# A change to a kernel

A Trainium2 kernel in raw Bass. Each change is traced through the code before it is run; then its result is given, and at the end why.

## The inputs

From the reference program:

~~~python
D_MODEL = 1024
BATCH = 1
SEQ = 256
DEPTH = 1
DEC_BATCH = 8
DEC_SEQ = 1
PAST_LEN = 1024
PAGE_SIZE = 128
SSD_EXPAND = 2
D_INNER = SSD_EXPAND * D_MODEL
SSD_HEAD_DIM = 64
SSD_HEADS = D_INNER // SSD_HEAD_DIM
SSD_GROUPS = 8
SSD_HEADS_PER_GROUP = SSD_HEADS // SSD_GROUPS
D_STATE = 128
CONV_W = 4
CONV_DIM = D_INNER + 2 * SSD_GROUPS * D_STATE
SSD_CHUNK = 128
ATT_HEADS = 16
ATT_HEAD_DIM = 64
ATT_WIDTH = ATT_HEADS * ATT_HEAD_DIM
KV_HEADS = 4
KV_REP = ATT_HEADS // KV_HEADS
IDX_HEADS = 8
IDX_DIM = 64
TOPK_KEYS_MAX = 256
Q_BLOCK = 128
NUM_BUCKETS = 32
MAX_DISTANCE = 128
PEER_HEADS = 8
PEER_N_KEYS = 128
PEER_EXPERTS = PEER_N_KEYS * PEER_N_KEYS
PEER_KEY_DIM = 256
PEER_HALF = PEER_KEY_DIM // 2
PEER_TOPK = 16
PEER_BLOCK = 128
EPS = 1e-6
IN_SPLITS = (D_INNER, CONV_DIM, SSD_HEADS,
             ATT_WIDTH, KV_HEADS * ATT_HEAD_DIM, KV_HEADS * ATT_HEAD_DIM,
             IDX_HEADS * IDX_DIM, IDX_DIM, IDX_HEADS,
             D_MODEL, D_MODEL)
~~~

The reference program's inputs, by name, type and shape:

~~~text
x_prompt: float32 [1, 256, 1024]
x_sample: float32 [8, 1, 1024]
cache_k: float32 [1, 80, 128, 4, 64]
cache_v: float32 [1, 80, 128, 4, 64]
cache_idx_k: float32 [1, 80, 128, 64]
state_ssm: float32 [1, 8, 32, 64, 128]
state_conv: float32 [1, 8, 3, 4096]
page_table: int32 [8, 8]
rel_bias: float32 [32, 16]
norm1_g: float32 [1, 1024]
w_in: float32 [1, 1024, 10344]
conv_w: float32 [1, 4, 4096]
conv_b: float32 [1, 4096]
dt_bias: float32 [1, 32]
a_log: float32 [1, 32]
d_skip: float32 [1, 32]
ssd_norm_g: float32 [1, 2048]
q_norm_g: float32 [1, 64]
k_norm_g: float32 [1, 64]
w_branch_a: float32 [1, 2048, 1024]
w_branch_b: float32 [1, 1024, 1024]
w_out: float32 [1, 1024, 1024]
norm2_g: float32 [1, 1024]
peer_wq: float32 [1, 1024, 2048]
peer_keys: float32 [1, 2, 8, 128, 128]
peer_u: float32 [1, 16384, 1024]
peer_v: float32 [1, 16384, 1024]
~~~

## The kernel

This version passes the check below. Parts that the changes do not touch are left out, as marked.

~~~python
from contextlib import ExitStack
import concourse.bass as bass
from concourse import mybir
import numpy as np
ALU = mybir.AluOpType
ACT = mybir.ActivationFunctionType
AX = mybir.AxisListType
F32 = mybir.dt.float32
I32 = mybir.dt.int32
U32 = mybir.dt.uint32
P = 128
D_MODEL, D_INNER, CONV_DIM = 1024, 2048, 4096
KD = D_MODEL // P
KI = D_INNER // P
KC = CONV_DIM // P
TP, TS = 256, 8
T = TP + TS
# ... lines 18 to 21 left out
HEADS, KVH, REP, HD = 16, 4, 4, 64
IH = 8
SSDH, GROUPS, NST = 32, 8, 128
# ... lines 25 to 29 left out
PH, PK, TOPK = 8, 128, 16
# ... lines 31 to 43 left out
WSLOTS, BANKS = 4, 2
IK_FIRST = 44
C_ID, C_ONES, C_J, C_TRI, C_BLK, C_NEGT, C_SELLO, C_SELHI, C_END = (P * i for i in range(9))
CX_N = 256
BIAS_N = 384
def tensors(nc, ctx, **shapes):
    return [ctx.enter_context(nc.sbuf_tensor(n, [s[0], *s[1:]], F32)) for n, s in shapes.items()]
# ... lines 51 to 55 left out
def signals(nc, ctx, prefix=""):
# ... lines 57 to 61 left out
    def sem(name):
        made.append(nc.alloc_semaphore(prefix + name))
        return made[-1]
    return sem
def norm_in(nc, k):
    with ExitStack() as ctx:
        sem = signals(nc, ctx)
        xsq, g1, rms = tensors(nc, ctx, n1_xsq=(P, KD, T), n1_g=(P, KD), n1_rms=(P, T))
        ps = ctx.enter_context(nc.psum_tensor("n1_ps", [P, 512], F32))
        x_loaded, c_loaded, squared, summed, rooted, inverted, done = (sem(n) for n in (
# ... lines 72 to 114 left out
        sem = signals(nc, ctx, "pi_")
# ... lines 116 to 193 left out
        sem = signals(nc, ctx, "lg_")
        self.w_loaded = [sem(f"w{s}") for s in range(self.SLOTS)]
        self.multiplied, self.evacuated = sem("mm"), sem("evac")
# ... lines 197 to 223 left out
def project_attention(nc, k):
    with ExitStack() as ctx:
        sem = signals(nc, ctx, "pr_")
# ... lines 227 to 239 left out
        def _(pe):
            for n in range(WSLOTS):
                pj.multiply(pe, n)
            with pe.Fori(1, N_ATT // WSLOTS) as i:
                for s in range(WSLOTS):
                    pe.wait_ge(pj.w_loaded[s], (i + 1) * 16)
                    pe.wait_ge(pj.evacuated, i * WSLOTS + s - BANKS + 1)
# ... lines 247 to 249 left out
                    mm.then_inc(pj.multiplied, 1)
            pj.multiply(pe, N_ATT)
        @block.scalar
        def _(act):
# ... lines 254 to 256 left out
            with act.Fori(0, N_ATT // WSLOTS) as i:
                for s in range(WSLOTS):
                    act.wait_ge(pj.multiplied, i * WSLOTS + s + 1)
                    act.activation(k.att[:, bass.ds(i * WSLOTS + s, 1), :], pj.ps[:, s % BANKS:s % BANKS + 1, 0:T],
                                   ACT.Copy).then_inc(pj.evacuated, 1)
            act.wait_ge(pj.multiplied, N_ATT + 1)
            act.activation(k.misc[:], pj.ps[:, N_ATT % BANKS, 0:T], ACT.Copy).then_inc(pj.evacuated, 1)
            act.wait_ge(pj.evacuated, N_ATT + 1)
# ... lines 265 to 271 left out
def prepare_attention(nc, k, tiles):
    with ExitStack() as ctx:
        sem = signals(nc, ctx)
        sq, rms, gqk, table, rel = tensors(nc, ctx, pa_sq=(P, 2, T), pa_rms=(P, 2, T), pa_g=(P, 2),
# ... lines 276 to 288 left out
        def _(sp):
# ... lines 290 to 303 left out
            sp.wait_ge(normed, NQ + NK)
# ... lines 305 to 309 left out
        def _(act):
            def square(n):
                if n >= 2:
                    act.wait_ge(summed, n - 1)
                act.activation(sq[:, n % 2], k.att[:, n, :], ACT.Square).then_inc(squared, 1)
            square(0)
            square(1)
            for n in range(NQ + NK):
                act.wait_ge(summed, n + 1)
                if n >= 2:
                    act.wait_ge(normed, n - 1)
                if n < NQ:
                    act.activation(rms[:, n % 2], ps[:, n % 2, 0:T], ACT.Sqrt, bias=k.eps64).then_inc(rooted, 1)
                else:
                    act.activation(rms[:, n % 2], ps[:, n % 2, 0:T], ACT.Sqrt, scale=1.0 / HD,
                                   bias=k.eps).then_inc(rooted, 1)
# ... lines 326 to 330 left out
        def _(pe):
# ... lines 332 to 339 left out
            for n in range(NQ + NK):
                pe.wait_ge(squared, n + 1)
                if n >= 2:
                    pe.wait_ge(rooted, n - 1)
                pe.matmul(ps[:, n % 2, 0:T], k.block, sq[:, n % 2], start=True, stop=True).then_inc(summed, 1)
# ... lines 345 to 347 left out
        def _(dve):
# ... lines 349 to 357 left out
            for n in range(NQ + NK):
                dve.wait_ge(rooted, n + 1)
                dve.reciprocal(rms[:, n % 2], rms[:, n % 2]).then_inc(inverted, 1)
                dve.wait_ge(inverted, n + 1)
                g = gqk[:, 0:1] if n < NQ else gqk[:, 1:2]
                dve.scalar_tensor_tensor(out=k.att[:, n, :], in0=k.att[:, n, :], scalar=g, in1=rms[:, n % 2],
                                         op0=ALU.mult, op1=ALU.mult).then_inc(normed, 1)
                for tile in share[n]:
                    k.proj.convolve(dve, tile)
            dve.wait_ge(normed, NQ + NK)
# ... lines 368 to 372 left out
def choose_prompt(nc, k, tiles):
    TAIL = 4
    with ExitStack() as ctx:
        sem = signals(nc, ctx)
# ... lines 377 to 380 left out
        weighed, multiplied, rectified, added, cut, found, replaced, masked, final = (sem("cp_" + n) for n in (
# ... lines 382 to 391 left out
        def _(pe):
            for n, (i, h) in enumerate(steps):
# ... lines 394 to 396 left out
                pe.matmul(ps[:, n % 4, 0:width(i)], k.att[half, IQ0 + h // 2, i * P:(i + 1) * P],
                          k.ikd[half, 0:width(i)], start=True, stop=True).then_inc(multiplied, 1)
# ... lines 399 to 403 left out
        def _(act):
            for n, (i, h) in enumerate(steps):
                act.wait_ge(multiplied, n + 1)
                if n >= 4:
                    act.wait_ge(added, n - 3)
                act.activation(r[:, n % 4, 0:width(i)], ps[:, n % 4, 0:width(i)], ACT.Relu,
                               scale=HD ** -0.5).then_inc(rectified, 1)
# ... lines 411 to 415 left out
        def _(dve):
            dve.tensor_scalar(iw[:], k.mnat[:, :, IW_P:IW_P + IH], IH ** -0.5, None, ALU.mult).then_inc(weighed, 1)
            dve.wait_ge(weighed, 1)
            for n, (i, h) in enumerate(steps):
                dve.wait_ge(rectified, n + 1)
                s = score[:, i, 0:width(i)]
                if h == 0:
                    dve.tensor_scalar(s, r[:, n % 4, 0:width(i)], iw[:, i, h:h + 1], None, ALU.mult
                                      ).then_inc(added, 1)
                else:
                    dve.wait_ge(added, n)
                    dve.scalar_tensor_tensor(out=s, in0=r[:, n % 4, 0:width(i)], scalar=iw[:, i, h:h + 1], in1=s,
                                             op0=ALU.mult, op1=ALU.add).then_inc(added, 1)
# ... lines 429 to 441 left out
            for i in range(2):
                dve.wait_ge(replaced, SEL_P // 4 - 1 + i)
                dve.tensor_scalar(k.negp[:, i, 0:width(i)], score[:, i, 0:width(i)], LOW, NEG,
                                  ALU.not_equal, ALU.mult).then_inc(masked, 1)
# ... lines 446 to 448 left out
        def _(pool):
            for tile in tiles:
                k.proj.tails(pool, tile)
            for i in range(2):
                pool.wait_ge(added, IH * (i + 1))
# ... lines 454 to 462 left out
def score_sample(nc, k):
    with ExitStack() as ctx:
        sem = signals(nc, ctx, "cs_")
# ... lines 466 to 471 left out
        cleared, spread, diag, weighed, turned, copied, scored, rectified, summed, read = (sem(n) for n in (
# ... lines 473 to 476 left out
        def _(pe):
# ... lines 478 to 483 left out
            def scores(b):
                pe.wait_ge(copied, b + 1)
                for half in range(2):
                    rows = slice(half * HD, half * HD + HD)
                    mm = pe.matmul(ps[0:TS * IH, half, :], iqd[rows, b, :], ikt[rows, b % 2, :],
                                   start=b == 0, stop=b == TS - 1)
                mm = pe.matmul(ps[0:TS * IH, 2, 0:1], iqd[0:HD, b, :], k.misc[0:HD, TP + b:TP + b + 1],
                               start=b == 0, stop=b == TS - 1)
                mm.then_inc(scored, 1)
# ... lines 493 to 507 left out
            mm.then_inc(summed, 1)
        @block.scalar
        def _(act):
            for b in range(TS):
                act.wait_ge(turned, b + 1)
                if b >= 2:
                    act.wait_ge(scored, b - 1)
                act.activation(ikt[:, b % 2, :], tr[:, b % 2, :], ACT.Copy).then_inc(copied, 1)
            act.wait_ge(scored, TS)
# ... lines 517 to 519 left out
            act.activation(r[:, PAST:NKS], ps[0:TS * IH, 2, 0:1], ACT.Relu, scale=HD ** -0.5).then_inc(rectified, 1)
        @block.vector
        def _(dve):
# ... lines 523 to 528 left out
            dve.tensor_scalar(wsel[:], small[0:TS * IH, 128:128 + TS], IH ** -0.5, None, ALU.mult).then_inc(weighed, 1)
            dve.wait_ge(weighed, 1)
            dve.tensor_tensor(wsel[:], wsel[:], k.own_ih, ALU.mult).then_inc(weighed, 1)
            dve.wait_ge(summed, 1)
# ... lines 533 to 536 left out
def attend_prompt(nc, k, tiles):
    NL, NPR, LAG_T, LAG_O = 3, 4, 2, 3
    with ExitStack() as ctx:
        sem = signals(nc, ctx)
# ... lines 541 to 544 left out
        logits, maxed, negated, expd, inverted, normed, turned, copied, mixed, out = (sem("ap_" + n) for n in (
            "logit", "max", "neg", "exp", "inv", "norm", "turn", "copy", "mix", "out"))
        top, = tensors(nc, ctx, cs_top=(TS, 8))
        found, replaced, masked = (sem("cs_" + n) for n in ("max", "rep", "mask"))
# ... lines 549 to 567 left out
        def _(pe):
            for m in range(N + LAG_O):
# ... lines 570 to 580 left out
                if 0 <= n < N:
                    i = steps[n][0]
                    pe.wait_ge(normed, n + 1)
# ... lines 584 to 601 left out
        def _(dve):
            for m in range(N + 1):
                if m < N:
# ... lines 605 to 609 left out
                    if m >= NPR:
                        dve.wait_ge(normed, m - NPR + 1)
# ... lines 612 to 615 left out
                    dve.tensor_scalar(s[:, 1:2], s[:, 0:1], -1.0, None, ALU.mult).then_inc(negated, 1)
                if m >= 1:
# ... lines 618 to 621 left out
                    dve.reciprocal(s[:, 3:4], s[:, 2:3]).then_inc(inverted, 1)
                    dve.wait_ge(inverted, n + 1)
                    dve.tensor_scalar(pr[:, n % NPR, 0:w], pr[:, n % NPR, 0:w], s[:, 3:4], None, ALU.mult
                                      ).then_inc(normed, 1)
# ... lines 626 to 634 left out
            dve.tensor_scalar(k.negs[:], k.negs[:], LOW, NEG, ALU.not_equal, ALU.mult).then_inc(masked, 1)
# ... lines 636 to 663 left out
def time_steps(nc, k, tiles):
    NP_, ALL = 2 * SSDH, 2 * SSDH + TS
    with ExitStack() as ctx:
        sem = signals(nc, ctx)
        bias, alog, x, a, e, u, l, seg, both = tensors(nc, ctx, **{"ts_" + n: (P, ALL) for n in "bias alog x a e u l".split()},
# ... lines 669 to 677 left out
        def _(sp):
            sp.dma_start(bias[:], k.d_dtb[:]).then_inc(c_loaded, 16)
# ... lines 680 to 685 left out
        def _(dve):
# ... lines 687 to 691 left out
            dve.tensor_tensor(x[rows, NP_:ALL], k.misc[rows, TP:T], bias[rows, NP_:ALL], ALU.add).then_inc(step_v, 1)
# ... lines 693 to 698 left out
            dve.reciprocal(e[:], u[:]).then_inc(step_v, 1)
            dve.wait_ge(step_v, 4)
            dve.tensor_tensor(e[:], a[:], e[:], ALU.mult).then_inc(step_v, 1)
# ... lines 702 to 713 left out
            dve.tensor_scalar(k.nac[:], ps[:, 0:NP_], -1.0, None, ALU.mult).then_inc(step_v, 1)
# ... lines 715 to 717 left out
            dve.tensor_tensor(k.dec[:], seg[:], k.dt[:, 0:NP_], ALU.mult).then_inc(last, 1)
            dve.wait_ge(widened, 1)
            dve.tensor_copy(k.ex[:], px[:, 0:KI * 2 * TS].rearrange("p (c n) -> p c n", c=KI)).then_inc(last, 1)
            dve.wait_ge(last, 2)
        @block.scalar
        def _(act):
# ... lines 724 to 726 left out
            act.activation(e[:], a[:], ACT.Exp, scale=-1.0).then_inc(step_a, 1)
# ... lines 728 to 740 left out
        def _(pe):
# ... lines 742 to 745 left out
            pe.matmul(ps[:, NP_:2 * NP_], k.ones, k.dA[:, 0:NP_], start=True, stop=True).then_inc(cumulated, 1)
# ... lines 747 to 752 left out
def ssd_chunk(nc, k, c):
    t0 = c * P
    with ExitStack() as ctx:
        sem = signals(nc, ctx, f"sc{c}_")
# ... lines 757 to 760 left out
        if c:
            sq, = tensors(nc, ctx, sn_sq=(P, 2, 2, T))
        tr = ctx.enter_context(nc.psum_tensor(f"sc{c}_tr", [P, 2, 512], F32))
        pl = ctx.enter_context(nc.psum_tensor(f"sc{c}_pl", [P, 2, 4, P], F32))
        py = ctx.enter_context(nc.psum_tensor(f"sc{c}_py", [P, 2, 512], F32))
# ... lines 766 to 770 left out
        squared, normsummed, sums_out, stored = (sem(n) for n in ("nsq", "nsum", "nout", "store"))
# ... lines 772 to 774 left out
        def _(pe):
# ... lines 776 to 801 left out
            def norm_sum(g):
                if not c or not 0 <= g < GROUPS:
                    return
                pe.wait_ge(squared, g + 1)
# ... lines 806 to 833 left out
        def _(act):
# ... lines 835 to 842 left out
            def square(g):
                if c and 0 <= g < GROUPS:
# ... lines 845 to 847 left out
                    act.activation(sq[:, g % 2], k.Y[:, 2 * g:2 * g + 2, :], ACT.Square).then_inc(squared, 1)
            def sums(g):
                if c and 0 <= g < GROUPS:
                    act.wait_ge(normsummed, g + 1)
                    act.activation(k.rms[:, g, :], tr[:, g % 2, 0:T], ACT.Copy).then_inc(sums_out, 1)
# ... lines 853 to 871 left out
            if c:
                act.wait_ge(sums_out, GROUPS)
        @block.vector
        def _(dve):
# ... lines 876 to 884 left out
            def finish(g):
# ... lines 886 to 888 left out
                for i in range(2):
                    o = dve.scalar_tensor_tensor(out=k.Y[:, 2 * g + i, t0:t0 + P], in0=k.xbc[:, 2 * g + i, t0:t0 + P],
                                                 scalar=k.dskip[:, 2 * g + i:2 * g + i + 1],
                                                 in1=py[:, g % 2, i * P:(i + 1) * P], op0=ALU.mult, op1=ALU.add)
                o.then_inc(y_skip, 1)
                if c:
                    hg = k.hT[:, g * 4 * HD:(g + 1) * 4 * HD]
                    dve.wait_ge(h_done, g + 1)
                    dve.tensor_tensor(hg.rearrange("p (h d) -> p h d", d=HD), hg.rearrange("p (h d) -> p h d", d=HD),
                                      heads(k.etot, 4 * g, 4).unsqueeze(2).broadcast_to([P, 4, HD]), ALU.mult
                                      ).then_inc(h_scaled, 1)
                    dve.wait_ge(h_scaled, g + 1)
                    dve.tensor_tensor(hg, hg, ph[:, 0:4 * HD], ALU.add).then_inc(h_out, 1)
                dve.wait_ge(y_skip, g + 1)
                yg = k.Y[:, 2 * g:2 * g + 2, t0:t0 + P]
                dve.tensor_tensor(yg, yg, k.zs[:, 2 * g:2 * g + 2, t0:t0 + P], ALU.mult).then_inc(y_out, 1)
            for g in range(GROUPS):
                dve.wait_ge(cumulated, g + 1)
                if g >= 2:
                    dve.wait_ge(em_ready, g - 1)
                dve.tensor_tensor(lm[:, g % 2], pl[:, g % 2], k.negt.unsqueeze(1).broadcast_to([P, 4, P]), ALU.add
                                  ).then_inc(lm_ready, 1)
                if g == 0:
                    dve.wait_ge(crossed_out, 2)
                if g:
                    finish(g - 1)
                if c:
                    dve.wait_ge(ea_ready, g + 1)
                    ct = k.xbc[:, KI + GROUPS + g, t0:t0 + P].unsqueeze(1).broadcast_to([P, 4, P])
                    dve.tensor_tensor(ce[:, g % 2], ea[:, g % 2], ct, ALU.mult).then_inc(carried, 1)
                dve.wait_ge(em_ready, g + 1)
                dve.tensor_tensor(mx[:, g % 2], em[:, g % 2], cb[:, g, :].unsqueeze(1).broadcast_to([P, 4, P]),
                                  ALU.mult).then_inc(mixed, 1)
            finish(GROUPS - 1)
            dve.wait_ge(y_out, GROUPS)
        if c:
            @block.sync
            def _(sp):
                sp.wait_ge(h_out, GROUPS)
                sp.dma_start(k.o_ssm_p[:], k.hT[:]).then_inc(stored, 16)
                sp.wait_ge(stored, 16)
class SampleState:
    SLOTS, UNITS, CT, GT = 3, 2 * TS, KI // 2, GROUPS // 2
    def __init__(self, nc, ctx, k):
# ... lines 933 to 938 left out
        sem = signals(nc, ctx, "ss_")
        self.loaded = [sem(f"ld{s}") for s in range(self.SLOTS)]
# ... lines 941 to 944 left out
    def load(self, sp, b):
        s = b % self.SLOTS
        if b >= self.SLOTS:
            sp.wait_ge(self.stored[s], 16 * (b // self.SLOTS))
            sp.wait_ge(self.read, (b - self.SLOTS + 1) * KI)
        sp.dma_start(self.h[:, s], self.k.d_state[b]).then_inc(self.loaded[s], 16)
    def store(self, sp, b):
        sp.wait_ge(self.updated, KI * (b + 1))
# ... lines 953 to 967 left out
    def fade(self, act, u):
        b, k = u // 2, self.k
        act.wait_ge(self.loaded[b % self.SLOTS], 16 * (b // self.SLOTS + 1))
        for i in range(self.CT):
            c = u % 2 * self.CT + i
            h = self.h[:, b % self.SLOTS, c, :]
            act.activation(h, h, ACT.Copy, scale=k.ex[:, c, TS + b:TS + b + 1]).then_inc(self.faded, 1)
    def update(self, dve, u):
        b, k = u // 2, self.k
        if u == 0:
            dve.tensor_tensor(self.dtx[:], self.new, k.ex[:, :, 0:TS], ALU.mult).then_inc(self.scaled, 1)
            dve.wait_ge(self.scaled, 1)
        dve.wait_ge(self.b_ready, u + 1)
        for i in range(self.CT):
# ... lines 982 to 984 left out
            dve.scalar_tensor_tensor(out=h, in0=self.pb[:, i // 2, :], scalar=self.dtx[:, c, b:b + 1], in1=h,
                                     op0=ALU.mult, op1=ALU.add).then_inc(self.updated, 1)
        dve.wait_ge(self.c_ready, u + 1)
        for i in range(self.CT):
# ... lines 989 to 992 left out
            dve.tensor_tensor_reduce(self.junk[:, n % 4], self.h[:, b % self.SLOTS, c, :], self.pc[:, i // 2, :],
                                     1.0, 0.0, ALU.mult, ALU.add, self.y[:, c, b:b + 1]).then_inc(self.read, 1)
    def finish(self, dve):
# ... lines 996 to 999 left out
        dve.wait_ge(self.read, TS * KI)
        dve.tensor_tensor(self.skip[:], self.skip[:], self.y[:], ALU.add).then_inc(self.closing, 1)
        dve.wait_ge(self.closing, 2)
        dve.tensor_tensor(k.ys[:], self.skip[:], k.zs[:, :, TP:T], ALU.mult).then_inc(self.closing, 1)
        dve.wait_ge(self.closing, 3)
def attend_sample(nc, k):
    NG, GP = 4, 4
    with ExitStack() as ctx:
        sem = signals(nc, ctx, "as_")
# ... lines 1009 to 1029 left out
        after = [[]] * VK + [[0, 1]] + shares(range(2, N_LAST), TS)
# ... lines 1031 to 1033 left out
        def load(eng, loaded, half, visit):
# ... lines 1035 to 1038 left out
            for i in (2 * half, 2 * half + 1):
# ... lines 1040 to 1044 left out
                eng.dma_start(kv[:, visit % NG, i:i + 1, :], cache[bass.ds(page, 1)].rearrange("a s n -> s a n")
                              ).then_inc(loaded[visit % NG], 16)
# ... lines 1047 to 1075 left out
        def _(pe):
# ... lines 1077 to 1113 left out
            pe.wait_ge(normed, 1)
# ... lines 1115 to 1144 left out
        def _(act):
# ... lines 1146 to 1155 left out
            act.activation(pr[:, 0:PAST].rearrange("p (a n) -> p a n", n=512), pl[:, 0:2, :], ACT.Exp,
                           bias=st[:, 3:4], accum_out=st[:, 4:5])
# ... lines 1158 to 1171 left out
        def _(dve):
# ... lines 1173 to 1189 left out
            dve.tensor_scalar(st[:, 3:4], st[:, 2:3], -1.0, None, ALU.mult).then_inc(negated, 1)
# ... lines 1191 to 1193 left out
            dve.reciprocal(st[:, 7:8], st[:, 6:7]).then_inc(maxed, 1)
            dve.wait_ge(maxed, 4)
            dve.tensor_scalar(pr[:], pr[:], st[:, 7:8], None, ALU.mult).then_inc(normed, 1)
            dve.wait_ge(normed, 1)
            dve.tensor_scalar(pd[:], k.own_h, pr[:, PAST:NKS], None, ALU.mult).then_inc(newed, 1)
# ... lines 1199 to 1213 left out
            dve.wait_ge(placed, 4)
def merge(nc, k):
    KB, SLOTS = KI + KD, 3
    with ExitStack() as ctx:
# ... lines 1218 to 1230 stand in the diff
        def _(sp):
            sp.dma_start(gn[:], k.d_gssd[:]).then_inc(g_loaded, 16)
            for n in range(KD):
                if n >= SLOTS:
                    sp.wait_ge(multiplied, n - SLOTS + 1)
# ... lines 1236 to 1241 left out
        def _(pe):
            def branch(n, out, columns, rhs):
                for c in columns:
                    if n == 0 and out is pa and c % 2 == 0:
                        pe.wait_ge(normed, c // 2 + 1)
# ... lines 1247 to 1249 left out
            def attention(n):
# ... lines 1251 to 1253 left out
                branch(n, pb, range(KI, KB), lambda c: k.yatt[:, c - KI, :])
            attention(0)
            attention(1)
            for n in range(KD):
# ... lines 1258 to 1263 stand in the diff
                if n >= 2:
                    pe.wait_ge(added, n - 1)
                for c in range(KD):
# ... lines 1267 to 1277 stand in the diff
            for g in range(GROUPS):
                dve.wait_ge(rooted, g + 1)
                dve.reciprocal(k.rms[:, g, :], k.rms[:, g, :]).then_inc(inverted, 1)
                dve.wait_ge(inverted, g + 1)
                for i in (2 * g, 2 * g + 1):
                    o = dve.scalar_tensor_tensor(out=k.Y[:, i, :], in0=k.Y[:, i, :], scalar=gn[:, i:i + 1],
                                                 in1=k.rms[:, g, :], op0=ALU.mult, op1=ALU.mult)
                o.then_inc(normed, 1)
            for n in range(KD):
                dve.wait_ge(multiplied, n + 1)
                if n >= 2:
                    dve.wait_ge(summed, n - 1)
                dve.tensor_tensor(part[:, n % 2, 0], pa[:, n % 2, 0:T], k.gate[:, n, :], ALU.mult).then_inc(gated, 1)
                dve.tensor_tensor(part[:, n % 2, 1], pb[:, n % 2, 0:T], k.gate[:, KD + n, :], ALU.mult
                                  ).then_inc(gated, 1)
                dve.wait_ge(gated, 2 * n + 2)
                dve.tensor_tensor(merged[:, n, :], part[:, n % 2, 0], part[:, n % 2, 1], ALU.add).then_inc(summed, 1)
            for n in range(KD):
                dve.wait_ge(out_done, n + 1)
                dve.tensor_tensor(k.xT[:, n, :], k.xT[:, n, :], po[:, n % 2, 0:T], ALU.add).then_inc(added, 1)
            dve.wait_ge(added, KD)
def peer_queries(nc, k):
# ... lines 1300 to 1355 stand in the diff
    SPER = PER * TS // P
    TILES = ((0, P), (P, P), (TP, TS))
    with ExitStack() as ctx:
        sem = signals(nc, ctx, "pe_")
        s, v, cand, eq, tv, fa, fb, e1, e2, idf, gsm = tensors(
            nc, ctx, pe_s=(P, 2 * PH, PK), pe_v=(P, 2 * PH, TOPK), pe_cand=(P, PH, TOPK * TOPK),
            pe_eq=(P, PER, TOPK), pe_tv=(P, PH, TOPK), pe_fa=(P, PER), pe_fb=(P, PER), pe_e1=(P, PER),
            pe_e2=(P, PER), pe_idf=(P, 2 * PH, TOPK), pe_gs=(P, PH))
        uv, hnat, a, gl, wt, dg, y = tensors(
# ... lines 1365 to 1371 left out
        ps = ctx.enter_context(nc.psum_tensor("pe_ps", [P, 4, 4, P], F32))
        ph = ctx.enter_context(nc.psum_tensor("pe_ph", [P, KD, P], F32))
        acc = ctx.enter_context(nc.psum_tensor("pe_acc", [P, KD, P], F32))
        repeated = sem("rep")
        gathered = [sem(f"ga{i}") for i in range(RING)]
        (scored, s_read, h_turned, h_read, step, subtracted, chosen, to_dram, moved, exped, indexed, dotted, gelued, weighed,
         diagonal, accumulated, y_read, y_out) = (sem(n) for n in (
             "score", "sread", "hturn", "hread", "step", "sub", "chosen", "todram", "moved", "exp", "index", "dot", "gelu",
             "w", "diag", "acc", "yread", "yout"))
# ... lines 1381 to 1398 stand in the diff
                    pe.wait_ge(h_read, n)
                if n == 2:
                    pe.wait_ge(repeated, KD)
                for c in range(KD):
# ... lines 1403 to 1405 left out
            for n, (t0, m) in enumerate(TILES):
# ... lines 1407 to 1411 left out
                def steps(i):
                    for r in range(RING):
                        pe.wait_ge(diagonal, BEFORE[n] + i * RING + r + 1)
                        lhsT = dg[:, r, :] if n < 2 else dg[:, r, 0:TS]
                        for half in range(2):
                            mm = pe.matmul(acc[0:m, 4 * half:4 * half + 4, :], lhsT,
                                           uv[:, r, D_MODEL + half * 512:D_MODEL + (half + 1) * 512],
                                           start=False, stop=False, skip_group_check=True)
# ... lines 1420 to 1427 stand in the diff
                    with pe.Fori(0, LOOPS[n]) as i:
                        steps(i)
                else:
                    steps(0)
        @block.scalar
        def _(act):
            def exponents(c):
                n, h0, h1 = CHOICES[c]
                g = gw[0:TILES[n][1], n, h0 * TOPK:h1 * TOPK]
                act.wait_ge(subtracted, c + 1)
                act.activation(g, g, ACT.Exp).then_inc(exped, 1)
            for n in range(3):
                act.wait_ge(h_turned, n + 1)
                act.activation(hnat[:, n, :], ph[:].rearrange("p c d -> p (c d)"), ACT.Copy).then_inc(h_read, 1)
# ... lines 1442 to 1448 stand in the diff
                    for r in range(RING):
                        at = BEFORE[n] + i * RING + r
                        act.wait_ge(dotted, at + 1)
                        act.activation(gl[:, r:r + 1], a[:, r:r + 1], ACT.Gelu_apprx_tanh).then_inc(gelued, 1)
                        act.wait_ge(gelued, at + 1)
                        g = gw[:, n, bass.ds(i * RING + r, 1)] if n < 2 else gws[:, bass.ds(i * RING + r, 1)]
                        act.activation(wt[:, r:r + 1], gl[:, r:r + 1], ACT.Copy, scale=g).then_inc(weighed, 1)
                        act.wait_ge(weighed, at + 1)
                        if n < 2:
                            act.activation(dg[:, r, :], k.ident, ACT.Copy, scale=wt[:, r:r + 1]).then_inc(diagonal, 1)
                        else:
                            act.activation(dg[:, r, 0:TS], k.own_h, ACT.Copy, scale=wt[:, r:r + 1]
                                           ).then_inc(diagonal, 1)
                if n == 0:
                    for c, turns in enumerate(TURNS):
# ... lines 1464 to 1471 stand in the diff
                else:
                    steps(0)
                act.wait_ge(accumulated, BEFORE[n] + LOOPS[n] * RING)
                if n:
# ... lines 1476 to 1481 left out
        def _(pool):
            for c in range(KD):
                pool.tensor_copy(hrep[:, c, :].rearrange("p (b i) -> p b i", b=TS),
                                 k.hN[:, c, TP:T].unsqueeze(2).broadcast_to([P, TS, P // TS])).then_inc(repeated, 1)
            for n in range(3):
                if n == 2:
                    pool.wait_ge(moved, 32)
# ... lines 1489 to 1495 stand in the diff
                        pool.wait_ge(accumulated, at - RING + 1)
                    src = idx[:, n, i:i + 1] if n < 2 else idxs[:, i:i + 1]
                    pool.indirect_dma_start(uv[:, r, :], None, k.d_uv[:], bass.IndirectOffsetOnAxis(
# ... lines 1499 to 1505 stand in the diff
            sp.dma_start(idxs[:], k.s_idx.rearrange("b (p n) -> (b p) n", n=SPER)).then_inc(moved, 16)
            sp.dma_start(gws[:], k.s_gw.rearrange("b (p n) -> (b p) n", n=SPER)).then_inc(moved, 16)
        @block.vector
        def _(dve):
# ... lines 1510 to 1516 left out
            def largest(lists, rest, values, places, read=None):
                for half in range(2):
# ... lines 1519 to 1528 left out
                    if half == 0:
# ... lines 1530 to 1540 left out
                        lists = rest
            reads = 0
            def choose(c):
                nonlocal reads
# ... lines 1545 to 1551 stand in the diff
                settled()
                v4 = v[0:m, 2 * h0:2 * h1].rearrange("p (h c) i -> p h c i", c=2)
                one(dve.tensor_tensor(cand[0:m, h0:h1].rearrange("p h (i j) -> p h i j", j=TOPK),
                                      v4[:, :, 0, :].unsqueeze(3).broadcast_to([m, H, TOPK, TOPK]),
# ... lines 1556 to 1558 left out
                sums = [cand[0:m, h, :] for h in range(h0, h1)]
                yield from largest(sums, sums, [tv[0:m, h, :] for h in range(h0, h1)],
# ... lines 1561 to 1588 left out
                dve.scalar_tensor_tensor(out=idx[0:m, n, at], in0=e1[0:m, at], scalar=float(PK), in1=e2[0:m, at],
                                         op0=ALU.mult, op1=ALU.add).then_inc(indexed, 1)
                dve.wait_ge(indexed, c + 1)
                dve.wait_ge(subtracted, c + 1)
            def weights(c):
                n, h0, h1 = CHOICES[c]
                m, H = TILES[n][1], h1 - h0
                if c:
                    dve.wait_ge(chosen, c)
                dve.wait_ge(exped, c + 1)
                g3 = gw[0:m, n, h0 * TOPK:h1 * TOPK].rearrange("p (h i) -> p h i", h=H)
                one(dve.tensor_reduce(gsm[0:m, 0:H], g3, AX.X, ALU.add))
                settled()
                one(dve.reciprocal(gsm[0:m, 0:H], gsm[0:m, 0:H]))
                settled()
                dve.tensor_tensor(g3, g3, gsm[0:m, 0:H].unsqueeze(2).broadcast_to([m, H, TOPK]), ALU.mult
                                  ).then_inc(chosen, 1)
            def dot(n, i, r, fresh=False):
# ... lines 1607 to 1610 left out
                dve.tensor_tensor_reduce(uv[:, r, 0:D_MODEL], uv[:, r, 0:D_MODEL], hnat[:, n, :], 1.0, 0.0,
                                         ALU.mult, ALU.add, a[:, r:r + 1]).then_inc(dotted, 1)
            for _ in choose(0):
                pass
            weights(0)
            dve.wait_ge(h_read, 3)
            for c, (first, end) in enumerate(TURNS):
                rest = choose(c + 1)
# ... lines 1619 to 1633 stand in the diff
            for r in range(RING):
                dot(2, 0, r)
def attend(nc, k, ctx):
    k.att, k.ikd, k.vnat, k.vnew, k.paged = tensors(
        nc, ctx, att=(P, N_ATT, T), ikd=(P, T), vnat=(P, 2, 2 * P), vnew=(TS, 2 * P), paged=(P, TS * PAGES * HD))
    k.pages = ctx.enter_context(nc.sbuf_tensor("pages", [1, TS * PAGES], I32))
    k.negs, k.xn = tensors(nc, ctx, negs=(TS, NKS), xn=(P, KD, T))
# ... lines 1641 to 1655 left out
def build(nc, ins, outs):
    k = Kept()
    (k.d_alog, k.d_cb, k.d_cik, k.d_ck, k.d_cst, k.d_cv, k.d_cw, k.d_cx, k.d_dskip, k.d_dtb, k.d_g1, k.d_g2,
     k.d_gqk, k.d_gssd, k.d_hot, k.d_hots, k.d_keys, k.d_old, k.d_pages, k.d_rel, k.d_relbh, k.d_spread,
     k.d_state, k.d_uv, k.d_w_ab, k.d_w_in, k.d_w_out, k.d_wq, k.d_xT)\
        = (ins[n] for n in IN_NAMES)
    (k.o_conv_p, k.o_conv_s, k.o_k, k.o_v, k.o_ik, k.o_y, k.o_ssm_p, k.o_ssm_s)\
        = (outs[n] for n in OUTS)
    k.n_pool = k.d_ck.shape[0]
    k.s_idx = nc.dram_tensor("s_idx", [TS, PH * TOPK], I32, kind="Internal").ap()
# ... lines 1666 to 1672 stand in the diff
        k.iota, k.own_ih, k.own_h = k.cx[:, 16:32], k.cx[0:TS * IH, 32:40], k.cx[:, 40:48]
        k.iwsel, k.rep_h = k.cx[:, 64:128], k.cx[0:TS, 128:256]
        with ExitStack() as first:
            k.gate, k.yatt, k.misc, k.mnat, k.zs, k.xbc = tensors(
                nc, first, gate=(P, 2 * KD, T), yatt=(P, KD, T), misc=(P, T), mnat=(P, 2, P), zs=(P, KI, T),
                xbc=(P, KC, CV))
            k.dt, k.dA, k.nac, k.dec, k.etot, k.ex, k.dskip, k.ys = tensors(
                nc, first, dt=(P, 72), dA=(P, 72), nac=(P, 64), dec=(P, 64), etot=(P, 64), ex=(P, KI, 2 * TS),
                dskip=(P, KI), ys=(P, KI, TS))
# ... lines 1682 to 1689 left out
        k.hN, k.pq, k.keys = tensors(nc, ctx, hN=(P, KD, T), pq=(P, 2 * PH, T), keys=(P, 2 * PH, PK))
# ... lines 1691 to 1720 left out
def kernel(x_prompt, x_sample, cache_k, cache_v, cache_idx_k, state_ssm, state_conv, page_table, rel_bias,
# ... lines 1722 to 1725 left out
    A = np.ascontiguousarray
# ... lines 1727 to 1754 left out
    arrays = dict(
# ... lines 1756 to 1766 left out
        d_g2=chan(npa(norm2_g)[0]), d_wq=tiles(npa(peer_wq)[0]),
        d_keys=A(npa(peer_keys)[0].transpose(3, 1, 0, 2).reshape(PK, 2 * PH, PK)),
# ... lines 1769 to 1791 left out
~~~

## The check

Each version is built for the chip and then run in the instruction-level simulator with its race detector on. The run must end, and the outputs must be finite and agree with the reference within bounds. A version can fail by a data race, a semaphore race, a deadlock, NaN or inf, wrong values, a read of memory that it has not written, or a refusal by the build. The simulator fills memory that was never written with NaN and refuses most reads of bytes that still belong to an earlier tile.

## Change 1, to the kernel above

~~~diff
--- before.py
+++ after.py
@@ -1218,13 +1218,15 @@
         sem = signals(nc, ctx, "mg_")
         w, wo, merged, part = tensors(nc, ctx, mg_w=(P, SLOTS, KB * P), mg_wo=(P, 4, KD * P), mg_m=(P, KD, T),
                                       mg_part=(P, 2, 2, T))
-        gn, = tensors(nc, ctx, mg_g=(P, KI))
+        gn, sq = tensors(nc, ctx, mg_g=(P, KI), mg_sq=(P, 2, T))
         pa = ctx.enter_context(nc.psum_tensor("mg_pa", [P, 2, 512], F32))
         pb = ctx.enter_context(nc.psum_tensor("mg_pb", [P, 2, 512], F32))
         po = ctx.enter_context(nc.psum_tensor("mg_po", [P, 2, 512], F32))
+        pn = ctx.enter_context(nc.psum_tensor("mg_pn", [P, 512], F32))
         w_loaded = [sem(f"w{s}") for s in range(SLOTS)]
         wo_loaded = [sem(f"wo{s}") for s in range(4)]
         multiplied, gated, summed, out_done, added = (sem(n) for n in ("mm", "gate", "sum", "out", "add"))
+        squared, square_summed, rms_ready = (sem(n) for n in ("sq", "sqsum", "rms2"))
         g_loaded, rooted, inverted, normed = (sem(n) for n in ("g", "root", "inv", "norm"))
         block = ctx.enter_context(nc.Block())
         @block.sync
@@ -1258,6 +1260,10 @@
                 if n >= 2:
                     attention(n)
                 branch(n, pa, range(KI), lambda c: k.Y[:, c, :]).then_inc(multiplied, 1)
+            def square_sum(n):
+                pe.wait_ge(squared, n + 1)
+                pe.matmul(pn[:, 0:T], k.ones, sq[:, n % 2, :], start=n == 0, stop=n == KD - 1
+                          ).then_inc(square_summed, 1)
             pe.wait_ge(summed, KD)
             for n in range(KD):
                 pe.wait_ge(wo_loaded[n % 4], 16 * (n // 4 + 1))
@@ -1267,11 +1273,23 @@
                     mm = pe.matmul(po[:, n % 2, 0:T], wo[:, n % 4, c * P:(c + 1) * P], merged[:, c, :],
                                    start=c == 0, stop=c == KD - 1)
                 mm.then_inc(out_done, 1)
+                if n >= 2:
+                    square_sum(n - 2)
+            for n in range(KD - 2, KD):
+                square_sum(n)
         @block.scalar
         def _(act):
             for g in range(GROUPS):
                 act.activation(k.rms[:, g, :], k.rms[:, g, :], ACT.Sqrt, scale=1.0 / (2 * P), bias=k.eps
                                ).then_inc(rooted, 1)
+            for n in range(KD):
+                act.wait_ge(added, n + 1)
+                if n >= 2:
+                    act.wait_ge(square_summed, n - 1)
+                act.activation(sq[:, n % 2, :], k.xT[:, n, :], ACT.Square).then_inc(squared, 1)
+            act.wait_ge(square_summed, KD)
+            act.activation(k.rms2[:], pn[:, 0:T], ACT.Sqrt, scale=1.0 / D_MODEL, bias=k.eps).then_inc(rms_ready, 1)
+            act.wait_ge(rms_ready, 1)
         @block.vector
         def _(dve):
             dve.wait_ge(g_loaded, 16)
@@ -1300,56 +1318,47 @@
     NT = 2 * PH
     with ExitStack() as ctx:
         sem = signals(nc, ctx, "pq_")
-        sq, rms, g2, w = tensors(nc, ctx, pq_sq=(P, KD, T), pq_rms=(P, T), pq_g=(P, KD), pq_w=(P, WSLOTS, KD * P))
+        g2, w = tensors(nc, ctx, pq_g=(P, KD), pq_w=(P, WSLOTS, KD * P))
         ps = ctx.enter_context(nc.psum_tensor("pq_ps", [P, WSLOTS, 512], F32))
-        pn = ctx.enter_context(nc.psum_tensor("pq_pn", [P, 512], F32))
         w_loaded = [sem(f"w{s}") for s in range(WSLOTS)]
-        loaded, squared, summed, rooted, inverted, normed, multiplied, evacuated = (sem(n) for n in (
-            "c", "sq", "sum", "root", "inv", "norm", "mm", "evac"))
+        g_loaded, k_loaded, inverted, normed, multiplied, evacuated = (sem(n) for n in ("g", "keys", "inv", "norm", "mm", "evac"))
         block = ctx.enter_context(nc.Block())
         @block.sync
         def _(sp):
-            sp.dma_start(g2[:], k.d_g2[:]).then_inc(loaded, 16)
-            sp.dma_start(k.keys[:], k.d_keys[:]).then_inc(loaded, 16)
+            sp.dma_start(g2[:], k.d_g2[:]).then_inc(g_loaded, 16)
             for n in range(NT):
                 if n >= WSLOTS:
                     sp.wait_ge(multiplied, n - WSLOTS + 1)
                 sp.dma_start(w[:, n % WSLOTS, :], k.d_wq[n]).then_inc(w_loaded[n % WSLOTS], 16)
-            sp.wait_ge(loaded, 32)
+                if n == WSLOTS - 1:
+                    sp.dma_start(k.keys[:], k.d_keys[:]).then_inc(k_loaded, 16)
+            sp.wait_ge(k_loaded, 16)
         @block.scalar
         def _(act):
-            act.activation(sq[:], k.xT[:], ACT.Square).then_inc(squared, 1)
-            act.wait_ge(summed, 1)
-            act.activation(rms[:], pn[:, 0:T], ACT.Sqrt, scale=1.0 / D_MODEL, bias=k.eps).then_inc(rooted, 1)
             for n in range(NT):
                 act.wait_ge(multiplied, n + 1)
                 act.activation(k.pq[:, n, :], ps[:, n % WSLOTS, 0:T], ACT.Copy).then_inc(evacuated, 1)
             act.wait_ge(evacuated, NT)
         @block.tensor
         def _(pe):
-            pe.wait_ge(squared, 1)
-            for c in range(KD):
-                mm = pe.matmul(pn[:, 0:T], k.ones, sq[:, c, :], start=c == 0, stop=c == KD - 1)
-            mm.then_inc(summed, 1)
             for n in range(NT):
                 pe.wait_ge(w_loaded[n % WSLOTS], 16 * (n // WSLOTS + 1))
                 if n >= WSLOTS:
                     pe.wait_ge(evacuated, n - WSLOTS + 1)
-                if n == 0:
-                    pe.wait_ge(normed, KD)
                 for c in range(KD):
+                    if n == 0:
+                        pe.wait_ge(normed, c + 1)
                     mm = pe.matmul(ps[:, n % WSLOTS, 0:T], w[:, n % WSLOTS, c * P:(c + 1) * P], k.hN[:, c, :],
                                    start=c == 0, stop=c == KD - 1)
                 mm.then_inc(multiplied, 1)
         @block.vector
         def _(dve):
-            dve.wait_ge(loaded, 32)
-            dve.wait_ge(rooted, 1)
-            dve.reciprocal(rms[:], rms[:]).then_inc(inverted, 1)
+            dve.reciprocal(k.rms2[:], k.rms2[:]).then_inc(inverted, 1)
             dve.wait_ge(inverted, 1)
+            dve.wait_ge(g_loaded, 16)
             for c in range(KD):
                 dve.scalar_tensor_tensor(out=k.hN[:, c, :], in0=k.xT[:, c, :], scalar=g2[:, c:c + 1],
-                                         in1=rms[:], op0=ALU.mult, op1=ALU.mult).then_inc(normed, 1)
+                                         in1=k.rms2[:], op0=ALU.mult, op1=ALU.mult).then_inc(normed, 1)
 def peer(nc, k):
     RING = 8
     PER = PH * TOPK
@@ -1381,18 +1390,21 @@
         block = ctx.enter_context(nc.Block())
         BEFORE = (0, PER, 2 * PER)
         LOOPS = (PER // RING, PER // RING, SPER // RING)
-        CHOICES = ((0, 0, 2), (0, 2, PH), (1, 0, PH), (2, 0, PH))
-        TURNS = ((0, 2), (2, LOOPS[0] // 2), (LOOPS[0] // 2, LOOPS[0]))
+        CHOICES = ((0, 0, 1), (0, 1, 3), (0, 3, PH), (1, 0, PH), (2, 0, PH))
+        FIRST = sum(n == 0 for n, _, _ in CHOICES)
+        TURNS = ((0, 1), (1, 3), (3, 8), (8, LOOPS[0]))
+        PACE = (4, 3, 1, 1)
         @block.tensor
         def _(pe):
             def scores(n):
                 t0, m = TILES[n]
                 if n:
-                    pe.wait_ge(s_read, n + 1)
+                    pe.wait_ge(s_read, n + FIRST - 1)
                 for i in range(2 * PH):
                     mm = pe.matmul(ps[0:m, i // 4, i % 4, :], k.pq[:, i, t0:t0 + m], k.keys[:, i, :],
                                    start=True, stop=True)
-                mm.then_inc(scored, 1)
+                    if n == 0 and i % 4 == 3 or i == 2 * PH - 1 and n:
+                        mm.then_inc(scored, 1)
             scores(0)
             for n in range(3):
                 if n:
@@ -1420,8 +1432,8 @@
                         mm.then_inc(accumulated, 1)
                 if n == 0:
                     for c, turns in enumerate(TURNS):
-                        if c:
-                            scores(c)
+                        if c >= FIRST - 1:
+                            scores(c - FIRST + 2)
                         with pe.Fori(*turns) as i:
                             steps(i)
                 elif n == 1:
@@ -1442,7 +1454,7 @@
             exponents(0)
             for n, (t0, m) in enumerate(TILES):
                 if n < 2:
-                    act.wait_ge(chosen, 1 + 2 * n)
+                    act.wait_ge(chosen, 1 + FIRST * n)
                 else:
                     act.wait_ge(moved, 32)
                 def steps(i):
@@ -1464,8 +1476,8 @@
                         with act.Fori(*turns) as i:
                             steps(i)
                         exponents(c + 1)
-                        if c == 0:
-                            act.wait_ge(chosen, 2)
+                        if c < FIRST - 1:
+                            act.wait_ge(chosen, c + 2)
                 elif n == 1:
                     with act.Fori(0, LOOPS[n]) as i:
                         steps(i)
@@ -1489,7 +1501,7 @@
                 for i in range(LOOPS[n] * RING):
                     at = BEFORE[n] + i
                     r = at % RING
-                    for c, (tile, h0, h1) in enumerate(CHOICES[0:3]):
+                    for c, (tile, h0, h1) in enumerate(CHOICES[0:-1]):
                         if (tile, h0 * TOPK) == (n, i):
                             pool.wait_ge(indexed, c + 1)
                     if at >= RING:
@@ -1499,7 +1511,7 @@
                         ap=src, axis=0)).then_inc(gathered[r], 16)
         @block.sync
         def _(sp):
-            sp.wait_ge(chosen, 4)
+            sp.wait_ge(chosen, len(CHOICES))
             sp.dma_start(k.s_idx[:], idx[0:TS, 2, :]).then_inc(to_dram, 16)
             sp.dma_start(k.s_gw[:], gw[0:TS, 2, :]).then_inc(to_dram, 16)
             sp.wait_ge(to_dram, 32)
@@ -1545,7 +1557,7 @@
                 n, h0, h1 = CHOICES[c]
                 m, H, N = TILES[n][1], h1 - h0, (h1 - h0) * TOPK
                 halves, at = range(2 * h0, 2 * h1), slice(h0 * TOPK, h1 * TOPK)
-                dve.wait_ge(scored, n + 1)
+                dve.wait_ge(scored, PH // 2 + n if n else (h1 + 1) // 2)
                 yield from largest([ps[0:m, i // 4, i % 4, :] for i in halves], [s[0:m, i, :] for i in halves],
                                    [v[0:m, i, :] for i in halves], [iv[0:m, i, :] for i in halves], s_read)
                 reads += 1
@@ -1619,15 +1631,14 @@
                 for i in range(first, end):
                     for r in range(RING):
                         dot(0, i, r, i == 0)
-                        next(rest, None)
-                        if c == 0:
+                        for _ in range(PACE[c]):
                             next(rest, None)
                 for _ in rest:
                     pass
-                if c == 0:
-                    weights(1)
-            weights(2)
-            weights(3)
+                if c < FIRST - 1:
+                    weights(c + 1)
+            weights(FIRST)
+            weights(FIRST + 1)
             with dve.Fori(0, LOOPS[1]) as i:
                 for r in range(RING):
                     dot(1, i, r)
@@ -1666,7 +1677,7 @@
     k.s_gw = nc.dram_tensor("s_gw", [TS, PH * TOPK], F32, kind="Internal").ap()
     k.s_table = nc.dram_tensor("s_table", [HEADS, BIAS_N], F32, kind="Internal").ap()
     with ExitStack() as ctx:
-        k.xT, k.cst, k.cx = tensors(nc, ctx, xT=(P, KD, T), cst=(P, C_END), cx=(P, CX_N))
+        k.xT, k.cst, k.cx, k.rms2 = tensors(nc, ctx, xT=(P, KD, T), cst=(P, C_END), cx=(P, CX_N), rms2=(P, T))
         k.ident, k.ones, k.flip, k.tri, k.block, k.negt, k.sello, k.selhi = (
             k.cst[:, a:a + P] for a in range(0, C_END, P))
         k.eps, k.eps64 = k.cx[:, 0:1], k.cx[:, 1:2]
~~~

### Trace

1. The diff in order.
 - merge buffers: adds SBUF `mg_sq` (P,2,T), PSUM `mg_pn` (one bank) and semaphores `squared`, `square_summed`, `rms_ready`.
 - merge PE: adds `square_sum(n)`, trailing the output projection by two.
 - merge ACT: adds squares of `k.xT` and a square root into `k.rms2`.
 - peer_queries: drops `sq`, `rms`, `pn` and their chain; splits `loaded` into `g_loaded` and `k_loaded`; PE waits `normed` per c.
 - peer: five CHOICES, four TURNS, `FIRST`, `PACE`; new counts on `scored`, `s_read`, `chosen`, `indexed`.
 - build: adds `rms2` (P,T).

2. Names and space. Is tensor `mg_sq` beside semaphore `mg_sq` a clash? The code already pairs tensor `mg_g` with `sem("g")` under prefix `mg_`, so the two name kinds coexist. `rms2` costs 264*4 = 1056 bytes throughout and `mg_sq` 2112 in merge. Peer_queries loses 8448+1056. The peak total cannot be formed, since several allocations are left out. Merge's own PSUM is pa 2 + pb 2 + po 2 + pn 1 = 7 banks of 8.

3. Merge, first trips. PE projects n=0 and n=1 into po slots 0 and 1. DVE adds, `added` 1 then 2. ACT waits `added` 1, squares into slot 0 (`squared` 1), then slot 1 (`squared` 2). At n=2 PE waits `added` 1, projects, then `square_sum(0)` waits `squared` 1 and makes `square_summed` 1. ACT square 2 waits `added` 3 and `square_summed` 1, so slot 0 has been read. No cycle: `added` 3 needs only `out_done` 3, which is issued before `square_sum(0)`.

4. Merge, middle and last. n=5: PE projects, then `square_sum(3)` needs `squared` 4, which needs `added` 4 and `square_summed` 2, both from earlier PE work. n=7: `square_sum(5)`, then the tail does 6 and 7, needing `squared` 7 and 8. ACT square 7 needs `square_summed` 6, from `square_sum(5)`. ACT then waits `square_summed` 8 and reads pn.

5. Does interleaving po groups with the open pn group lose sums? The Trainium skill's PSUM page says a first matmul clears written-bits over its own 2 KiB bank and the written quadrants only. pn and each po slot are separate banks, and pn starts only at n == 0. The sum survives. ACT is the only reader of pn, after the last PE write there, so no bank collision either.

6. ACT reads `k.xT[:, n, :]` after `added` n+1, while DVE writes later slices: disjoint. `k.rms2[:]` is written over all (P,T) by ACT, and `act.wait_ge(rms_ready, 1)` holds the block open until it lands. Operands are SBUF or PSUM float32, legal for ACT; width 264 fits a bank.

7. peer_queries. DVE takes the reciprocal in place, then `dve.wait_ge(inverted, 1)` before use: the same-engine read after write is covered. `g_loaded` 16 comes from one DMA only, so no other completion can fill it. `k_loaded` likewise, and SP waits for it before the block ends, ahead of peer's use of `k.keys`. The keys DMA is issued at n=3 once, since WSLOTS is 4.

8. PE at n=0 waits `normed` 1..8 just before reading `k.hN[:, c, :]`. For n≥1 the count is already 8. The removed `squared`, `summed`, `rooted` waits go with their whole chain; `rms2` was finished in merge, and nothing printed still names `pq_rms`.

9. `scored`. For n=0 increments fall at i=3,7,11,15: values 1..4. n=1 gives 5, n=2 gives 6. Choice 0 reads i=0,1 (bank 0) and waits (1+1)//2=1. Choice 1 reads i=2..5 (banks 0,1) and waits 2. Choice 2 reads 6..15 and waits 4. Choices 3 and 4 wait 5 and 6. Can DVE reading bank 0 collide with PE still writing? PE is then in banks 1..3, and `ps[0:m, i // 4, ...]` is exactly one 2 KiB bank per i//4. Closed.

10. `s_read`. `largest(..., s_read)` is called once per choice and `reads += 1` follows it; the increment itself is left out. The old waits 2 and 3 fit one per choice with two tile-0 choices. The new `n + FIRST - 1` is 3 and 4: three tile-0 choices, then tile 1. Consistent, and every bank is read before the overwrite.

11. Turn 0 (i=0). DVE runs choose(0), weights(0), dots 0..7 with choose(1). ACT handles entries 0..7 after `chosen` 1, then `exponents(1)` on `subtracted` 2, then waits `chosen` 2. DVE weights(1) waits `exped` 2 and gives `chosen` 2. ACT's steps need only dots already issued. No cycle.

12. Turn 1 (i=1,2), entries 8..23. Pool at i=16 waits `indexed` 2, from choose(1), complete before this turn. The gate columns 16..47 are covered by `chosen` 2. DVE meanwhile writes columns 48..127 in choose(2): disjoint. Then exponents(2), weights(2), `chosen` 3, which ACT waits at c=1 (1 < 2).

13. Turn 2 (i=3..7), entries 24..63. Columns from 48 need `chosen` 3 and `indexed` 3: both waited. PE at c=2 calls scores(1), waiting `s_read` 3, from choose(2). DVE emits dot(0,3,0), then choose(3) waits `scored` 5. PE reaches scores(1) after steps i<3, needing diagonals to 24, from dots to 24, all issued, and gates under `chosen` 2. Could the gather at 24 be stuck? It needs `accumulated` 17, from turn 1. Closed.

14. Turn 3 (i=8..15), entries 64..127. PE scores(2) waits `s_read` 4 from choose(3), finished by `for _ in rest` in turn 2. DVE's choose(4) waits `scored` 6 after dot(0,8,0). That needs PE's turn 2, whose gates were chosen already. Index bounds: choose(c+1), exponents(c+1) end at 4; `PACE` has four entries.

15. After tile 0: weights(3) waits `exped` 4 and `chosen` 3; weights(4) waits 5 and 4. ACT tile 1 waits `chosen` 4. Pool at (1,0) waits `indexed` 4. SP waits `chosen` 5 before copying tile 2, and Pool's tile 2 waits `moved` 32. DVE runs weights(4) before the tile-1 loop, so `moved` is reachable.

16. Is the one-trip loop `Fori(0, 1)` on PE and ACT wrong? Its values are i=0 only: waits r+1, columns r. DVE unrolls the same 8 dots. No printed line rejects it. The one-list case of `largest` for H=1 runs through left-out lines; choose(0) now has two half lists and one sum list, and the slices `range(2 * h0, 2 * h1)` agree. `PACE` changes only how soon steps of `rest` are issued between dots; dot writes `uv` and `a`, disjoint from choose's buffers. `step` counts are untouched by dot.

17. Weighing. Every changed count agrees with its increments, and no wait cycle appears. The residue is the unseen interior of `largest` with a single list, the one-trip loop, and the 3 KiB of growth in merge. The riskiest new access is PE's scores(1) overwriting `ps` after three staged choices, closed by `pe.wait_ge(s_read, n + FIRST - 1)`. The forecast is a pass.

Verdict before the run: it passes the check (chance of passing: 84 in 100).

### Result

The version passed the check.

## Why change 1 passed

A near version failed with a data race:

~~~text
PsumBankConflict: PSUM bank conflict (core 0): DVE READ(pe_ps) and the earlier PE WRITE(pe_ps) both use PSUM bank 0, partitions 0-31, and nothing orders them: the earlier instruction is PE instruction #2081 and engine DVE is only synchronized with PE instructions through #2079.
Prior Instruction I-9037 :  PE Matmult out=[dt.float32@pe_ps_set+384:[[2048, 128], [1, 128]]] in=[dt.float32@keys_set+384:[[2048, 128], [1, 128]], dt.float32@pq_set+792:[[4224, 128], [1, 128]]] start_tensor_calc=True stop_tensor_calc=True tile_size=(128, 128) tile_position=(0, 0) 
[cut]
~~~

From that version to this one:

~~~diff
--- before.py
+++ after.py
@@ -903,5 +903,5 @@
                 yg = k.Y[:, 2 * g:2 * g + 2, t0:t0 + P]
                 dve.tensor_tensor(yg, yg, k.zs[:, 2 * g:2 * g + 2, t0:t0 + P], ALU.mult).then_inc(y_out, 1)
-            def mask(g):
+            for g in range(GROUPS):
                 dve.wait_ge(cumulated, g + 1)
                 if g >= 2:
@@ -909,12 +909,8 @@
                 dve.tensor_tensor(lm[:, g % 2], pl[:, g % 2], k.negt.unsqueeze(1).broadcast_to([P, 4, P]), ALU.add
                                   ).then_inc(lm_ready, 1)
-            mask(0)
-            for g in range(GROUPS):
                 if g == 0:
                     dve.wait_ge(crossed_out, 2)
-                else:
+                if g:
                     finish(g - 1)
-                if g + 1 < GROUPS:
-                    mask(g + 1)
                 if c:
                     dve.wait_ge(ea_ready, g + 1)
@@ -1408,7 +1404,6 @@
                     mm = pe.matmul(ps[0:m, i // 4, i % 4, :], k.pq[:, i, t0:t0 + m], k.keys[:, i, :],
                                    start=True, stop=True)
-                    if n == 0 and i // 2 + 1 in [h1 for _, _, h1 in CHOICES[0:FIRST - 1]] and i % 2:
+                    if n == 0 and i % 4 == 3 or i == 2 * PH - 1 and n:
                         mm.then_inc(scored, 1)
-                mm.then_inc(scored, 1)
             scores(0)
             for n in range(3):
@@ -1563,5 +1558,5 @@
                 m, H, N = TILES[n][1], h1 - h0, (h1 - h0) * TOPK
                 halves, at = range(2 * h0, 2 * h1), slice(h0 * TOPK, h1 * TOPK)
-                dve.wait_ge(scored, c + 1)
+                dve.wait_ge(scored, PH // 2 + n if n else (h1 + 1) // 2)
                 yield from largest([ps[0:m, i // 4, i % 4, :] for i in halves], [s[0:m, i, :] for i in halves],
                                    [v[0:m, i, :] for i in halves], [iv[0:m, i, :] for i in halves], s_read)
~~~

The easiest place to break is the split of tile 0's scores. DVE now starts choice 0 while PE is still issuing `scores(0)`, and the matmuls for i = 0..3 all write bank 0 of `pe_ps`. The passing version signals only after a whole bank, `if n == 0 and i % 4 == 3 or i == 2 * PH - 1 and n:`, and DVE waits for every bank it reads with `(h1 + 1) // 2`. That gives 1 for h1 = 1, 2 for h1 = 3 and 4 for h1 = 8. PE's later tile-0 writes are then in other banks.

The near version signalled after i = 1 and i = 5, and DVE waited `c + 1`. Choice 0 therefore started after i = 1, with i = 2 and 3 still to come in bank 0. The message agrees: the PE write at `pe_ps_set+384` is i = 3 (3 * 128), instruction #2081, while DVE is ordered only through #2079, which fits i = 1. The columns are disjoint, but the bank is the same.

The deciding rule is in the message and in the Trainium skill's PSUM page: order two engines by bank and quadrant, not by address. That page says that such an overlap raises a hardware error on trn2. Choice 1's signal came early in the near version too (after i = 5, bank 1 written until i = 7), but DVE starts choice 1 only after `dve.wait_ge(h_read, 3)`, which follows all of `scores(0)`.

The trace in hindsight. The forecast was right, and step 9 decided it: it counted the four signals, mapped each choice to its banks and closed the collision because "PE is then in banks 1..3". The near version failed at exactly that point. The last step named a different access as riskiest, `s_read` before `scores(1)`; its count holds. Step 10 rested on the left-out `s_read` increment, and step 16 on the left-out body of `largest` and the first lines of `dot`. The simulator pass settles the doubts about the single-list case, the one-trip `Fori` and the space for `rms2` and `mg_sq`, as far as the build and simulator go.

To carry over. When a change lets VectorE start on part of a group of matmul results, check that each signal comes after the last TensorE write to every PSUM bank that the reader touches, not merely after the columns it reads.
